# Branch-merge stage reworked: earlier release of a scratch pool, gate scaling moved to an earlier pass, and the merged result summed in DRAM by accumulating DMA

A Trainium2 kernel in Tile, reviewed for correctness before it was run.

## The reference

~~~python
import jax, jax.numpy as jnp
from jax import lax
import numpy as np
D_MODEL = 2048
BATCH = 1
SEQ = 512
DEPTH = 1
CHUNK = 64
EPS = 1e-6
RET_HEADS = 8
RET_DK = 256
RET_DV = 256
RET_QK_WIDTH = RET_HEADS * RET_DK
RET_WIDTH = RET_HEADS * RET_DV
ROPE_THETA = 10000.0
SSD_EXPAND = 2
SSD_WIDTH = SSD_EXPAND * D_MODEL
SSD_HEADDIM = 64
SSD_HEADS = SSD_WIDTH // SSD_HEADDIM
SSD_GROUPS = 8
SSD_HPG = SSD_HEADS // SSD_GROUPS
SSD_STATE = 128
SSD_CONV = 4
SSD_CONV_DIM = SSD_WIDTH + 2 * SSD_GROUPS * SSD_STATE
DT_MIN = 0.001
DT_MAX = 0.1
SPLITS = (RET_QK_WIDTH, RET_QK_WIDTH, RET_WIDTH, RET_WIDTH,
          SSD_WIDTH, SSD_CONV_DIM, SSD_HEADS, D_MODEL, D_MODEL)
IN_PROJ_DIM = sum(SPLITS)
kernel_name = "retention_ssd_gated_hybrid"
f32 = jnp.float32
def rmsnorm(x, w):
    xf = x.astype(f32)
    y = xf * lax.rsqrt(jnp.mean(xf * xf, axis=-1, keepdims=True) + EPS)
    return (y * w.astype(f32)).astype(x.dtype)
def to_chunks(t):
    b, s = t.shape[0], t.shape[1]
    return jnp.moveaxis(t.reshape((b, s // CHUNK, CHUNK) + t.shape[2:]), 1, 0)
def from_chunks(t):
    t = jnp.moveaxis(t, 0, 1)
    return t.reshape((t.shape[0], t.shape[1] * t.shape[2]) + t.shape[3:])
def rope(t, positions):
    half = t.shape[-1] // 2
    inv_freq = ROPE_THETA ** (-jnp.arange(half, dtype=f32) / half)
    ang = positions.astype(f32)[..., None] * inv_freq
    cos, sin = jnp.cos(ang)[:, :, None, :], jnp.sin(ang)[:, :, None, :]
    t1, t2 = t[..., :half], t[..., half:]
    return jnp.concatenate([t1 * cos - t2 * sin, t2 * cos + t1 * sin], axis=-1)
def retention(q, k, v, positions):
    b, s, _ = q.shape
    q = rope(q.reshape(b, s, RET_HEADS, RET_DK).astype(f32), positions)
    k = rope(k.reshape(b, s, RET_HEADS, RET_DK).astype(f32), positions) * (RET_DK ** -0.5)
    v = v.reshape(b, s, RET_HEADS, RET_DV).astype(f32)
    log_gamma = jnp.log1p(-(2.0 ** (-5.0 - jnp.arange(RET_HEADS, dtype=f32))))
    idx = jnp.arange(CHUNK, dtype=f32)
    intra = jnp.exp(jnp.abs(idx[:, None] - idx[None, :]) * log_gamma[:, None, None])
    q_decay = jnp.exp((idx[:, None] + 1.0) * log_gamma[None, :])[None, :, :, None]
    k_decay = jnp.exp((CHUNK - 1.0 - idx[:, None]) * log_gamma[None, :])[None, :, :, None]
    chunk_decay = jnp.exp(CHUNK * log_gamma)[None, :, None, None]
    def step(state, inp):
        qc, kc, vc = inp
        scores = jnp.einsum('blhd,bshd->bhls', qc, kc) * intra
        y = jnp.einsum('bhls,bshv->blhv', scores, vc)
        y = y + jnp.einsum('blhd,bhdv->blhv', qc, state) * q_decay
        state = state * chunk_decay + jnp.einsum('bshd,bshv->bhdv', kc * k_decay, vc)
        return state, y
    state0 = jnp.zeros((b, RET_HEADS, RET_DK, RET_DV), f32)
    _, y = lax.scan(step, state0, (to_chunks(q), to_chunks(k), to_chunks(v)))
    y = from_chunks(y)
    mu = jnp.mean(y, axis=-1, keepdims=True)
    var = jnp.mean(jnp.square(y - mu), axis=-1, keepdims=True)
    y = (y - mu) * lax.rsqrt(var + EPS)
    return y.reshape(b, s, RET_WIDTH)
def ssd(xbc, dt_raw, conv_w, conv_b, dt_bias, a_log, d_skip):
    b, s, _ = xbc.shape
    xbc = lax.conv_general_dilated(
        xbc.astype(f32), conv_w.astype(f32)[:, None, :], window_strides=(1,),
        padding=[(SSD_CONV - 1, 0)], dimension_numbers=('NWC', 'WIO', 'NWC'),
        feature_group_count=SSD_CONV_DIM) + conv_b.astype(f32)
    xbc = jax.nn.silu(xbc)
    gn = SSD_GROUPS * SSD_STATE
    xs = xbc[..., :SSD_WIDTH].reshape(b, s, SSD_GROUPS, SSD_HPG, SSD_HEADDIM)
    bm = xbc[..., SSD_WIDTH:SSD_WIDTH + gn].reshape(b, s, SSD_GROUPS, SSD_STATE)
    cm = xbc[..., SSD_WIDTH + gn:].reshape(b, s, SSD_GROUPS, SSD_STATE)
    dt = jax.nn.softplus(dt_raw.astype(f32) + dt_bias.astype(f32)).reshape(b, s, SSD_GROUPS, SSD_HPG)
    a = dt * (-jnp.exp(a_log.astype(f32))).reshape(SSD_GROUPS, SSD_HPG)
    xdt = xs * dt[..., None]
    causal = jnp.tril(jnp.ones((CHUNK, CHUNK), dtype=bool))[None, :, :, None, None]
    def step(state, inp):
        xc, bc, cc, ac = inp
        acum = jnp.cumsum(ac, axis=1)
        seg = acum[:, :, None] - acum[:, None, :]
        decay = jnp.exp(jnp.where(causal, seg, -jnp.inf))
        cb = jnp.einsum('blgn,bsgn->blsg', cc, bc)
        y = jnp.einsum('blsg,blsgh,bsghp->blghp', cb, decay, xc)
        y = y + jnp.einsum('blgn,bghpn->blghp', cc, state) * jnp.exp(acum)[..., None]
        tail = jnp.exp(acum[:, -1:] - acum)
        state = (state * jnp.exp(acum[:, -1])[..., None, None]
                 + jnp.einsum('bsgn,bsgh,bsghp->bghpn', bc, tail, xc))
        return state, y
    state0 = jnp.zeros((b, SSD_GROUPS, SSD_HPG, SSD_HEADDIM, SSD_STATE), f32)
    _, y = lax.scan(step, state0, (to_chunks(xdt), to_chunks(bm), to_chunks(cm), to_chunks(a)))
    y = from_chunks(y) + d_skip.astype(f32).reshape(SSD_GROUPS, SSD_HPG)[..., None] * xs
    return y.reshape(b, s, SSD_WIDTH)
def setup_inputs(seed: int = 0) -> dict:
    key = jax.random.key(seed)
    ks = jax.random.split(key, 16)
    x = jax.random.normal(ks[0], (BATCH, SEQ, D_MODEL), f32)
    offset = jax.random.randint(ks[1], (BATCH, 1), 0, 100000, dtype=jnp.int32)
    positions = offset + jnp.arange(SEQ, dtype=jnp.int32)[None, :]
    norm1_w = 1.0 + 0.02 * jax.random.normal(ks[2], (DEPTH, D_MODEL), f32)
    w_in = jax.random.normal(ks[3], (DEPTH, D_MODEL, IN_PROJ_DIM), f32) * D_MODEL ** -0.5
    conv_w = jax.random.normal(ks[4], (DEPTH, SSD_CONV, SSD_CONV_DIM), f32) * SSD_CONV ** -0.5
    conv_b = 0.01 * jax.random.normal(ks[5], (DEPTH, SSD_CONV_DIM), f32)
    u = jax.random.uniform(ks[6], (DEPTH, SSD_HEADS), f32)
    dt0 = jnp.exp(u * (np.log(DT_MAX) - np.log(DT_MIN)) + np.log(DT_MIN))
    dt_bias = dt0 + jnp.log(-jnp.expm1(-dt0))
    a_log = jnp.log(jax.random.uniform(ks[7], (DEPTH, SSD_HEADS), f32, minval=1.0, maxval=16.0))
    d_skip = 1.0 + 0.1 * jax.random.normal(ks[8], (DEPTH, SSD_HEADS), f32)
    ssd_norm_w = 1.0 + 0.02 * jax.random.normal(ks[9], (DEPTH, SSD_WIDTH), f32)
    w_br_ret = jax.random.normal(ks[10], (DEPTH, RET_WIDTH, D_MODEL), f32) * RET_WIDTH ** -0.5
    w_br_ssd = jax.random.normal(ks[11], (DEPTH, SSD_WIDTH, D_MODEL), f32) * SSD_WIDTH ** -0.5
    w_out = jax.random.normal(ks[12], (DEPTH, D_MODEL, D_MODEL), f32) * D_MODEL ** -0.5
    norm_f_w = 1.0 + 0.02 * jax.random.normal(ks[13], (D_MODEL,), f32)
    return {"x": x, "positions": positions, "norm1_w": norm1_w, "w_in": w_in,
            "conv_w": conv_w, "conv_b": conv_b, "dt_bias": dt_bias, "a_log": a_log,
            "d_skip": d_skip, "ssd_norm_w": ssd_norm_w, "w_br_ret": w_br_ret,
            "w_br_ssd": w_br_ssd, "w_out": w_out, "norm_f_w": norm_f_w}
def reference(x, positions, norm1_w, w_in, conv_w, conv_b, dt_bias, a_log, d_skip,
              ssd_norm_w, w_br_ret, w_br_ssd, w_out, norm_f_w):
    offsets = [int(o) for o in np.cumsum(SPLITS)[:-1]]
    for l in range(DEPTH):
        h = rmsnorm(x, norm1_w[l])
        proj = jnp.einsum('bsd,de->bse', h, w_in[l])
        q, k, v, g_ret, z, xbc, dt_raw, gate_r, gate_s = jnp.split(proj, offsets, axis=-1)
        y_r = (retention(q, k, v, positions) * jax.nn.silu(g_ret.astype(f32))).astype(x.dtype)
        y_s = ssd(xbc, dt_raw, conv_w[l], conv_b[l], dt_bias[l], a_log[l], d_skip[l])
        y_s = rmsnorm((y_s * jax.nn.silu(z.astype(f32))).astype(x.dtype), ssd_norm_w[l])
        p_r = jnp.einsum('bse,ed->bsd', y_r, w_br_ret[l])
        p_s = jnp.einsum('bse,ed->bsd', y_s, w_br_ssd[l])
        merged = jax.nn.sigmoid(gate_r) * p_r + jax.nn.sigmoid(gate_s) * p_s
        x = x + jnp.einsum('bsd,de->bse', merged, w_out[l])
    return rmsnorm(x, norm_f_w)
_drawn_inputs = setup_inputs
def setup_inputs(seed=0):
    import zlib
    import numpy as np
    out = dict(_drawn_inputs(seed))
    spreads = {}
    factors = {'norm1_w': 2.998,
     'conv_b': 8.0,
     'ssd_norm_w': 59.582,
     'norm_f_w': 21.271,
     'd_skip': 59.602}
    for name, (base, spread) in spreads.items():
        noise = np.random.default_rng([zlib.crc32(name.encode()), seed]).standard_normal(out[name].shape)
        drawn = base * np.exp(spread * noise) if base else spread * noise
        out[name] = __import__('jax').numpy.asarray(drawn.astype(out[name].dtype))
    for name, factor in factors.items():
        out[name] = (out[name] * factor).astype(out[name].dtype)
    return out
~~~

## The kernel before

This version passed the check below.

~~~python
import math
import numpy as np
import concourse.bass as bass
import concourse.tile as tile
from concourse import mybir
F32 = mybir.dt.float32
F32R = mybir.dt.float32r
I32 = mybir.dt.int32
AF = mybir.ActivationFunctionType
ALU = mybir.AluOpType
PSUM = bass.MemoryType.PSUM
DRAM = bass.MemoryType.DRAM
P = 128
T = 512
TB = T // P
D = 2048
KD = D // P
NH = 8
DK = 256
SH = 64
SW = 4096
NG = 8
EPS = 1e-6
QO, KO, VO, GO = 0, 2048, 4096, 6144
ZO, XO, BO, CO = 8192, 12288, 16384, 17408
DTO, GRO, GSO = 18432, 18496, 20544
C_ID, C_TRI, C_ONE, C_FREQ, C_END = 0, 128, 256, 384, 386
def _parts_of_inverse_two_pi():
    digits = 0.15915494309189533576888376337251436203445964574045644874766734405889
    from fractions import Fraction
    def atan_inv(n, bits):
        one = 1 << bits
        term = one // n
        total, k, sign = term, 1, 1
        while term:
            term //= n * n
            k += 2
            sign = -sign
            total += sign * (term // k)
        return total
    bits = 240
    pi = 4 * (4 * atan_inv(5, bits) - atan_inv(239, bits))
    inv = Fraction(1 << bits, 2 * pi)
    assert abs(float(inv) - digits) < 1e-15
    parts = []
    for i in range(5):
        step = Fraction(1, 1 << (14 + 12 * i))
        n = inv // step
        parts.append(float(n * step))
        inv -= n * step
    return parts
def constants():
    c = np.zeros((P, C_END), np.float32)
    c[:, C_ID:C_ID + P] = np.eye(P)
    c[:, C_TRI:C_TRI + P] = np.triu(np.ones((P, P)))
    c[:, C_ONE:C_ONE + P] = 1.0
    c[:, C_FREQ] = (10000.0 ** (-np.arange(128, dtype=np.float64) / 128)).astype(np.float32)
    j, x = np.arange(P)[:, None], np.arange(T)[None, :]
    decay = np.zeros((NH, P, T), np.float64)
    for h in range(NH):
        lg = math.log1p(-(2.0 ** (-5.0 - h)))
        decay[h] = np.exp(lg * np.abs(x - j)) / 16.0
        decay[h][(j >= 64) & (x < 64)] = 0.0
    return c, decay.astype(np.float32)
SEVEN = (((0, 0, 1, 0), (1, 0, 3, 2), (1, 1, 0, 5)),
         ((2, 0, 5, 3), (2, 1, 4, 4)),
         ((3, 0, 6, 1), (3, 1, 2, 6)))
ALL, A1, A2 = slice(0, 2), slice(0, 4, 3), slice(1, 3)
FOUR = (((0, ALL, 1, A1),), ((1, ALL, 3, A2),), ((2, ALL, 0, A1),), ((3, ALL, 2, A2),))
PASSES = ((((0, 0, 1, 0), (0, 1, 0, 0)), ((1, 0, 3, 2), (1, 1, 2, 2))),
          (((2, 0, 1, 3), (2, 0, 3, 1), (2, 1, 0, 3), (2, 1, 2, 1)),))
NP = KD // 2
LAST = 3
FB, HB, LB = 3, 7, 6
PLAIN2 = (0, 7)
PLAIN_Q, PLAIN_K, PLAIN_V, PLAIN_G = (0,), (0,), (0,), ()
PLAIN_B, PLAIN_X, PLAIN_Z, PLAIN_M = (), (0,), (), (15,)
PRIO = 30
class InOrder:
    def __init__(self, tc, engine):
        self.tc, self.engine, self.last = tc, engine, None
    def __getattr__(self, name):
        def call(*args, **kw):
            ins = getattr(self.engine, name)(*args, **kw).ins
            if self.last is not None:
                self.tc.add_manual_dep(
                    ins, self.last,
                    mybir.DependencyInfo(mybir.DependencyClass.NoSync, mybir.DependencyReason.DATA),
                    reason="order of issue")
            self.last = ins.name
        return call
def hybrid_block(tc, A, out):
    nc = tc.nc
    PE, ACT, DVE, POOL, SP = nc.tensor, nc.scalar, nc.vector, nc.gpsimd, nc.sync
    from contextlib import ExitStack
    ctx = ExitStack()
    cst = ctx.enter_context(tc.tile_pool(name="cst", bufs=1))
    hp = ctx.enter_context(tc.tile_pool(name="hp", bufs=1))
    wp = ctx.enter_context(tc.tile_pool(name="wp", bufs=1))
    op = ctx.enter_context(tc.tile_pool(name="op", bufs=2))
    dp = ctx.enter_context(tc.tile_pool(name="dp", bufs=1, space=DRAM))
    acc = ctx.enter_context(tc.tile_pool(name="acc", bufs=1, space=PSUM))
    att = ctx.enter_context(tc.tile_pool(name="att", bufs=4, space=PSUM))
    w_in, w_r, w_s, w_o = A["w_in"][0], A["w_br_ret"][0], A["w_br_ssd"][0], A["w_out"][0]
    def att_tile():
        return att.tile([P, T], F32, name="att")
    def split(dst_hi, dst_lo, src):
        ACT.copy(dst_hi, src)
        DVE.tensor_tensor(dst_lo, src, dst_hi.bitcast(F32), op=ALU.subtract)
    X, R = [None] * NP, [None] * NP
    def raw_tile(i):
        R[i] = hp.tile([P, 6, 256], F32, name=f"r{i}", tag=f"b{i}")
        return R[i][:, 0:4, :].rearrange("p (r h) t -> p r (h t)", r=2)
    def high(k, x):
        return X[k][0][:, x, :] if isinstance(x, slice) or x < 4 else X[k][1][:, x - 4, :]
    def low(k, x):
        if isinstance(x, slice):
            return X[k][0][:, x.start + 4:x.stop + 4:x.step, :]
        return X[k][0][:, x + 4, :] if x < 4 else X[k][1][:, x - 1, :]
    def first_half(i, DVE=DVE, ACT=ACT):
        f, t = R[i], hp.tile([P, 8, 256], F32R, name=f"a{i}", tag=f"a{i}")
        X[i] = [t, None]
        DVE.tensor_tensor(f[:, 4, :], f[:, 0, :], f[:, 1, :], op=ALU.subtract)
        ACT.copy(t[:, 0:4, :], f[:, 1:5, :])
        yield
        DVE.tensor_tensor(t[:, 4:8, :], f[:, 1:5, :], t[:, 0:4, :].bitcast(F32), op=ALU.subtract)
        yield
    def second_half(i, g, DVE=DVE, ACT=ACT):
        f = R[i]
        DVE.tensor_tensor(g[:, 0:2, :], f[:, 0:5:4, :], f[:, 2:3, :].to_broadcast([P, 2, 256]), op=ALU.add)
        DVE.tensor_tensor(g[:, 2, :], f[:, 3, :], g[:, 1, :], op=ALU.subtract)
        t = X[i][1] = hp.tile([P, 6, 256], F32R, name=f"b{i}", tag=f"b{i}")
        ACT.copy(t[:, 0:3, :], g)
        yield
        DVE.tensor_tensor(t[:, 3:6, :], g, t[:, 0:3, :].bitcast(F32), op=ALU.subtract)
        yield
    def second_halves(room):
        for i in range(NP):
            list(second_half(i, room[i % 2]))
    def pair_rows(f):
        return f[:, 0:4, :].rearrange("p (r h) t -> p r (h t)", r=2)
    def rows(src, i):
        return src[i * 256:(i + 1) * 256, :].rearrange("(r p) t -> p r t", p=P)
    def load_operands(src, n=NP):
        for i in range(NP):
            if i < n:
                SP.dma_start(out=raw_tile(i), in_=rows(src, i))
            list(first_half(i))
    def products(parts, pt, groups, PE=PE, after=None):
        started, ws = set(), []
        plain = groups is not SEVEN
        n = 4 if plain else 7
        def go(k, p):
            b, half, w, x = p
            hi, lo = ws[k]
            xh, xl = high(k, x), low(k, x)
            wh, wl = hi[:, w, :], lo[:, w, :]
            o = pt[b][:, half, :]
            PE.matmul(o, wh, xh, start=b not in started, stop=False, skip_group_check=True)
            PE.matmul(o, wh, xl, start=False, stop=False, skip_group_check=True)
            PE.matmul(o, wl, xh, start=False, stop=(k == NP - 1), skip_group_check=True)
            started.add(b)
        for k in range(NP):
            with tc.high_priority(offset=PRIO):
                if k % 2 == 0:
                    f2 = wp.tile([P, 2, 7, P], F32, name="wf", bufs=FB)
                    for m in range(2):
                        c = 0
                        v = pair_rows(f2[:, m])
                        for ap in parts:
                            w = ap.shape[-1]
                            SP.dma_start(out=v[:, :, c:c + w], in_=rows(ap, k + m))
                            c += w
                    if not plain:
                        DVE.tensor_tensor(f2[:, :, 4:6, :], f2[:, :, 1:3, :],
                                          f2[:, :, 0:1, :].to_broadcast([P, 2, 2, P]), op=ALU.subtract)
                        DVE.tensor_tensor(f2[:, :, 0, :], f2[:, :, 2, :], f2[:, :, 4, :], op=ALU.add)
                        DVE.tensor_tensor(f2[:, :, 6, :], f2[:, :, 3, :], f2[:, :, 0, :], op=ALU.subtract)
                f = f2[:, k % 2]
                hi = wp.tile([P, 7, P], F32R, name="whi", bufs=HB)
                lo = wp.tile([P, 7, P], F32R, name="wlo", bufs=LB)
                split(hi[:, :n, :], lo[:, :n, :], f[:, :n, :])
            ws.append((hi, lo))
            if k < NP - LAST:
                for g in groups:
                    for p in g:
                        go(k, p)
            if after and k == 1:
                after()
        for g in groups:
            for k in range(NP - LAST, NP):
                for p in g:
                    go(k, p)
    def unit(parts, alt=False, plain=False):
        if alt:
            pt = [att_tile().rearrange("p (h t) -> p h t", h=2) for b in range(4)]
        else:
            pt = [acc.tile([P, 2, 256], F32, name=f"pb{b}") for b in range(4)]
        products(parts, pt, FOUR if plain else SEVEN)
        o = op.tile([P, 4, 256], F32, name="o")
        with tc.high_priority():
            if plain:
                for c in range(2):
                    ACT.copy(o[:, 2 * c:2 * c + 2, :], pt[2 * c][:, 0:1, :].to_broadcast([P, 2, 256]))
                    DVE.tensor_tensor(o[:, 2 * c, :], pt[2 * c][:, 1, :], o[:, 2 * c, :], op=ALU.add)
                    DVE.tensor_tensor(o[:, 2 * c:2 * c + 2, :], pt[2 * c + 1], o[:, 2 * c:2 * c + 2, :], op=ALU.add)
            else:
                p1, u = o[:, 0, :], o[:, 0:4:3, :]
                ACT.copy(p1, pt[0][:, 0, :])
                DVE.tensor_tensor(o[:, 1:3, :], pt[1], p1[:, None, :].to_broadcast([P, 2, 256]), op=ALU.add)
                DVE.tensor_tensor(u, o[:, 2:3, :].to_broadcast([P, 2, 256]), pt[2], op=ALU.subtract)
                DVE.tensor_tensor(o[:, 2, :], o[:, 0, :], pt[2][:, 1, :], op=ALU.subtract)
                DVE.tensor_tensor(u, pt[3], u, op=ALU.add)
        flat = o.rearrange("p s t -> p (s t)")
        return flat[:, 512:], flat[:, :512]
    cc = cst.tile([P, C_END], F32, name="cc")
    ident, tri, ones = (cc[:, c:c + P] for c in (C_ID, C_TRI, C_ONE))
    freq = cc[:, C_FREQ:C_FREQ + 1]
    nw = cst.tile([P, KD], F32, name="nw")
    SP.dma_start(out=nw, in_=A["norm1_w"])
    mhalf = cst.tile([P, TB], F32, name="mhalf")
    POOL.memset(mhalf, -0.5)
    rstd = cst.tile([P, TB], F32, name="rstd")
    R1 = cst.tile([P, T], F32, name="R1")
    yr_d = dp.tile([D, T], F32, name="yr_d")
    ys_d = dp.tile([SW, T], F32, name="ys_d")
    gr_d = dp.tile([D, T], F32, name="gr_d")
    gs_d = dp.tile([D, T], F32, name="gs_d")
    ps_d = dp.tile([D, T], F32, name="ps_d")
    m_d = dp.tile([D, T], F32, name="m_d")
    mm_d = dp.tile([D, T], F32, name="mm_d")
    A_d = dp.tile([SH, T], F32, name="A_d")
    E_d = dp.tile([SH, T], F32, name="E_d")
    eps = cst.tile([P, 1], F32, name="eps")
    POOL.memset(eps, EPS)
    def inverse_root(dst, ps, y, z, n, DVE=DVE, ACT=ACT):
        ACT.activation(y, ps, AF.Abs_reciprocal_sqrt, scale=1.0 / n, bias=eps)
        DVE.tensor_scalar(z, ps, 1.0 / n, EPS, op0=ALU.mult, op1=ALU.add)
        DVE.tensor_tensor(dst, y, y, op=ALU.mult)
        DVE.scalar_tensor_tensor(dst, dst, -0.5, z, op0=ALU.mult, op1=ALU.mult)
        DVE.scalar_tensor_tensor(dst, dst, 1.5, y, op0=ALU.add, op1=ALU.mult)
    bg_ctx = ExitStack()
    bg = bg_ctx.enter_context(tc.tile_pool(name="bg", bufs=1))
    def room(tag):
        return bg.tile([P, 8, 256], F32, name=tag, tag=tag)
    sst_ctx = ExitStack()
    sst = sst_ctx.enter_context(tc.tile_pool(name="sst", bufs=1)).tile([P, 4, TB, SH], F32, name="sst")
    dt, At, tail, cd = (sst[:, i] for i in range(4))
    fm = sst[:, 0:2].rearrange("p a b c -> p (a b c)")
    rope_ctx = ExitStack()
    rope = rope_ctx.enter_context(tc.tile_pool(name="rope", bufs=1))
    cosR = rope.tile([P, T], F32, name="cosR")
    sinR = rope.tile([P, T], F32, name="sinR")
    def rotary_tables(x, fr, DVE):
        turn, a1, a2, ki = (x[:, i, :] for i in range(4))
        pos_i, ki = turn.bitcast(I32), ki.bitcast(I32)
        yield DVE.tensor_copy(fr, pos_i)
        yield DVE.tensor_scalar(fr, fr, freq, None, op0=ALU.mult)
        yield DVE.tensor_copy(a1.bitcast(F32R), fr)
        yield DVE.tensor_tensor(a2, fr, a1, op=ALU.subtract)
        c = _parts_of_inverse_two_pi()
        def wrap():
            yield DVE.tensor_copy(ki, turn)
            yield DVE.tensor_tensor(turn, turn, ki, op=ALU.subtract)
        first = True
        for a, cs in ((a1, c[:3]), (a2, c[:2])):
            for v in cs:
                dst = turn if first else fr
                yield DVE.tensor_scalar(ki, a, v, None, op0=ALU.mult)
                yield DVE.scalar_tensor_tensor(dst, a, v, ki, op0=ALU.mult, op1=ALU.subtract)
                if not first:
                    yield DVE.tensor_tensor(turn, turn, fr, op=ALU.add)
                    yield from wrap()
                first = False
        for a, cs in ((a1, c[3:]), (a2, c[2:4])):
            for v in cs:
                yield DVE.scalar_tensor_tensor(turn, a, v, turn, op0=ALU.mult, op1=ALU.add)
        yield from wrap()
        yield DVE.tensor_scalar(turn, turn, 0.49999997, -0.49999997, op0=ALU.min, op1=ALU.max)
        two_pi = 2.0 * math.pi
        ACT.activation(sinR, turn, AF.Sin, scale=two_pi)
        DVE.tensor_scalar(fr, turn, -1.0, None, op0=ALU.mult)
        DVE.tensor_tensor(fr, fr, turn, op=ALU.max)
        DVE.tensor_scalar(fr, fr, -1.0, 0.25, op0=ALU.mult, op1=ALU.add)
        ACT.activation(cosR, fr, AF.Sin, scale=two_pi)
        yield None
    pe, act, dve = (InOrder(tc, e) for e in (PE, ACT, DVE))
    early = [hp.tile([P, 8 * 256], F32, name=f"e{i}", tag=f"a{i}") for i in range(NP)]
    raw = [raw_tile(i) for i in range(NP)]
    wdt = early[7][:, :2 * T].rearrange("p (k c) -> p k c", k=KD)
    rooms = room("A8"), room("B8")
    angles = rooms[1].rearrange("p (n h) t -> p n (h t)", h=2)
    act.dma_start(out=angles[:, 0, :].bitcast(I32), in_=A["positions"].partition_broadcast(P))
    for i in range(NP):
        SP.dma_start(out=raw[i], in_=rows(A["xT"], i))
        if i == 0:
            SP.dma_start(out=cc, in_=A["consts"])
    steps = rotary_tables(angles, rooms[0][:, 6:8, :].rearrange("p h t -> p (h t)"), dve)
    def step(n):
        for _ in range(n):
            next(steps, None)
    act.activation(rstd[:, :1], eps, AF.Abs_reciprocal_sqrt)
    step(1)
    ps = att_tile()
    for i in range(NP):
        x, y = raw[i], early[i][:, 2 * T:].rearrange("p (r t) -> p r t", r=2)
        if i < NP - 1:
            act.activation(y, x, AF.Square)
            dve.tensor_tensor(y[:, 0, :], y[:, 0, :], y[:, 1, :], op=ALU.add)
            pe.matmul(ps, ones, y[:, 0, :], start=(i == 0), stop=False)
            if i:
                step(1)
            if i == 4:
                act.dma_start(out=wdt, in_=w_in[:, DTO:DTO + SH].rearrange("(k p) c -> p k c", p=P))
        else:
            for r in range(2):
                act.activation(y[:, r, :], x[:, r, :], AF.Square)
                pe.matmul(ps, ones, y[:, r, :], start=False, stop=(r == 1))
    dve.tensor_tensor(wdt, wdt, nw[:, :, None].to_broadcast([P, KD, SH]), op=ALU.mult)
    inverse_root(R1, ps, early[1][:, :T], early[2][:, :T], D, dve, act)
    pdt = att_tile()
    for k in range(KD):
        pe.matmul(pdt[k % 2 * SH:(k % 2 + 1) * SH, :], wdt[:, k, :], raw[k // 2][:, k % 2, :],
                  start=(k < 2), stop=(k >= KD - 2))
    ACT.copy(fm, pdt)
    pr = att_tile()
    for tb in range(TB):
        pe.matmul(pr[:, 2 * tb:2 * tb + 2], R1[:, tb * P:(tb + 1) * P], ident[:, :2], start=True, stop=True)
    DVE.tensor_copy(rstd, pr[:, 0:2 * TB:2])
    def normalized(i):
        for r in range(2):
            x, k = raw[i][:, r, :], 2 * i + r
            dve.scalar_tensor_tensor(x, x, nw[:, k:k + 1], R1, op0=ALU.mult, op1=ALU.mult)
        yield from first_half(i, dve, act)
    ahead = [normalized(i) for i in range(NP)]
    next(ahead[0])
    for i in range(NP):
        if i + 1 < NP:
            next(ahead[i + 1])
        next(ahead[i])
    def step_sizes(v, pool):
        u, w, s, s2 = (v[:, i, :].rearrange("p (c h) -> p c h", c=TB) for i in range(4))
        dtb = pool.tile([P, SH], F32, name="dtb")
        SP.dma_start(out=dtb, in_=A["dt_bias"].partition_broadcast(P))
        na = pool.tile([P, SH], F32, name="na")
        SP.dma_start(out=na, in_=A["a_log"].partition_broadcast(P))
        ACT.activation(na, na, AF.Exp)
        pt = att_tile()
        for tb in range(TB):
            for n in range(2):
                PE.matmul(pt[:, tb * SH:(tb + 1) * SH], fm[:, tb * P:(tb + 1) * P], ident[:, n * SH:(n + 1) * SH],
                          start=(n == 0), stop=(n == 1))
        for tb in range(TB):
            DVE.scalar_tensor_tensor(u[:, tb, :], pt[:, tb * SH:(tb + 1) * SH], rstd[:, tb:tb + 1], dtb,
                                     op0=ALU.mult, op1=ALU.add)
        DVE.tensor_scalar(w, u, -1.0, None, op0=ALU.mult)
        DVE.tensor_tensor(w, w, u, op=ALU.min)
        ACT.activation(w, w, AF.Exp)
        DVE.tensor_scalar(s, w, 2.0, None, op0=ALU.add)
        DVE.reciprocal(s, s)
        DVE.tensor_tensor(s, s, w, op=ALU.mult)
        DVE.tensor_tensor(s2, s, s, op=ALU.mult)
        DVE.tensor_scalar(w, s2, 2.0 / 17, 2.0 / 15, op0=ALU.mult, op1=ALU.add)
        for n in (13, 11, 9, 7, 5, 3):
            DVE.tensor_tensor(w, w, s2, op=ALU.mult)
            DVE.tensor_scalar(w, w, 2.0 / n, None, op0=ALU.add)
        DVE.tensor_tensor(w, w, s2, op=ALU.mult)
        DVE.tensor_tensor(w, w, s, op=ALU.mult)
        DVE.scalar_tensor_tensor(w, s, 2.0, w, op0=ALU.mult, op1=ALU.add)
        DVE.scalar_tensor_tensor(dt, u, 0.0, w, op0=ALU.max, op1=ALU.add)
        a = w
        for tb in range(TB):
            DVE.scalar_tensor_tensor(a[:, tb, :], dt[:, tb, :], -1.0, na, op0=ALU.mult, op1=ALU.mult)
        av = a.rearrange("p c h -> p (c h)")
        pa = att_tile()
        PE.matmul(pa[:, :TB * SH], tri, av, start=True, stop=True)
        DVE.tensor_copy(At.rearrange("p c h -> p (c h)"), pa[:, :TB * SH])
        pl = att_tile()
        PE.matmul(pl[:, :TB * SH], ones, av, start=True, stop=True)
        DVE.tensor_tensor(tail.rearrange("p c h -> p (c h)"), pl[:, :TB * SH],
                          At.rearrange("p c h -> p (c h)"), op=ALU.subtract)
        ACT.activation(tail, tail, AF.Exp)
        ACT.activation(cd.rearrange("p c h -> p (c h)"), pl[:, :TB * SH], AF.Exp)
        pf = att_tile()
        for tb in range(TB):
            PE.transpose(pf[:SH, tb * P:(tb + 1) * P], At[:, tb, :], ident)
        Af = R1[:SH, :]
        DVE.tensor_copy(Af, pf[:SH, :])
        Ef = v[:SH, 0:2, :].rearrange("p a b -> p (a b)")
        ACT.dma_start(out=A_d, in_=Af)
        ACT.activation(Ef, pf[:SH, :], AF.Exp)
        ACT.dma_start(out=E_d, in_=Ef)
    with tc.tile_pool(name="ret", bufs=1) as rp:
        vs, qk = rooms
        v, sg = vs[:, 0:4, :], vs[:, 4:8, :].rearrange("p (i h) t -> p i (h t)", i=2)
        qk = qk.rearrange("p (n i h) t -> p n i (h t)", n=2, i=2)
        for h in range(NH):
            dec = sg[:, 0, :]
            SP.dma_start(out=dec, in_=A["decay"][h])
            c = h * DK
            def cols(o):
                return [w_in[:, o + c:o + c + DK]]
            def rotate(off, r):
                p1, p2 = unit(cols(off), plain=h in (PLAIN_Q if off == QO else PLAIN_K))
                DVE.tensor_tensor(r[:, 0, :], p1, cosR, op=ALU.mult)
                DVE.tensor_tensor(r[:, 1, :], p2, cosR, op=ALU.mult)
                DVE.tensor_tensor(p2, p2, sinR, op=ALU.mult)
                DVE.tensor_tensor(r[:, 0, :], r[:, 0, :], p2, op=ALU.subtract)
                DVE.tensor_tensor(p1, p1, sinR, op=ALU.mult)
                DVE.tensor_tensor(r[:, 1, :], r[:, 1, :], p1, op=ALU.add)
                return r
            def values():
                for i, x in enumerate(unit(cols(VO), plain=h in PLAIN_V)):
                    ps = att_tile()
                    for tb in range(TB):
                        sl = slice(tb * P, (tb + 1) * P)
                        PE.transpose(ps[:, sl], x[:, sl], ident)
                    ACT.copy(v[:, :, i * P:(i + 1) * P], ps.rearrange("p (b e) -> p b e", b=TB))
            def gate():
                for i, x in enumerate(unit(cols(GO), plain=h in PLAIN_G)):
                    ACT.activation(sg[:, i, :], x, AF.Silu)
            if h == 0:
                values()
                gs = rp.tile([P, 2, 3, 256], F32, name="g", tag="g")
                ahead = [second_half(i, gs[:, i % 2], dve) for i in range(NP)]
                next(ahead[0])
                for i in range(NP):
                    if i + 1 < NP:
                        next(ahead[i + 1])
                    next(ahead[i])
                    step(4)
                step(99)
            q = rotate(QO, qk[:, 0])
            k = rotate(KO, qk[:, 1])
            pt = []
            pts = rp.tile([P, 10 * P], F32, name="pts", tag="g")
            for sb in range(TB):
                n = T - sb * P
                ps = att_tile()
                for i in range(2):
                    PE.matmul(ps[:, :n], k[:, i, sb * P:(sb + 1) * P], q[:, i, sb * P:], start=(i == 0), stop=(i == 1))
                t = pts[:, (4 * sb - sb * (sb - 1) // 2) * P:][:, :n]
                DVE.tensor_tensor(t, ps[:, :n], dec[:, :n], op=ALU.mult)
                pt.append(t)
            if h:
                values()
            gate()
            mv = rp.tile([P, TB, 2], F32, name="mv")
            rs = rp.tile([P, TB], F32, name="rs")
            yT = [att_tile(), att_tile()]
            for lb in range(TB):
                ps = att_tile()
                for sb in range(lb + 1):
                    PE.matmul(ps[:, :DK], pt[sb][:, (lb - sb) * P:(lb - sb + 1) * P], v[:, sb, :],
                              start=(sb == 0), stop=(sb == lb))
                stt = rp.tile([P, 6], F32, name="stt", bufs=2)
                DVE.bn_stats(stt, ps[:, :DK])
                DVE.bn_aggr(mv[:, lb, :], stt)
                DVE.tensor_scalar(rs[:, lb:lb + 1], mv[:, lb, 1:2], EPS, None, op0=ALU.add)
                POOL.tensor_tensor(rs[:, lb:lb + 1], rs[:, lb:lb + 1], mhalf[:, :1], op=ALU.pow)
                yn = rp.tile([P, DK], F32, name="yn")
                DVE.scalar_tensor_tensor(mv[:, lb, 1:2], mv[:, lb, 0:1], -1.0, rs[:, lb:lb + 1],
                                         op0=ALU.mult, op1=ALU.mult)
                ACT.activation(yn, ps[:, :DK], AF.Identity, scale=rs[:, lb:lb + 1], bias=mv[:, lb, 1:2])
                for i in range(2):
                    PE.transpose(yT[i][:, lb * P:(lb + 1) * P], yn[:, i * P:(i + 1) * P], ident)
            for i in range(2):
                DVE.tensor_tensor(sg[:, i, :], yT[i], sg[:, i, :], op=ALU.mult)
            ACT.dma_start(out=rows(yr_d, h), in_=sg)
            if h == 0:
                step_sizes(v, rp)
    rope_ctx.close()
    with tc.tile_pool(name="ssd", bufs=1) as sp:
        cw = sp.tile([P, 48, 5], F32, name="cw")
        SP.dma_start(out=cw, in_=A["conv"])
        dsk = sp.tile([P, 32], F32, name="dsk")
        SP.dma_start(out=dsk, in_=A["dskip"])
        sq = R1
        sn = sp.tile([P, 32], F32, name="sn")
        SP.dma_start(out=sn, in_=A["ssd_norm_w"])
        g8 = room("A8").rearrange("p (n h) t -> p n (h t)", n=4)
        x8 = room("B8").rearrange("p (n h) t -> p n (h t)", n=4)
        Bt, Ct = g8[:, 0], g8[:, 1]
        Bk, CB = (g8[:, i].rearrange("p (c n) -> p c n", c=TB) for i in (2, 3))
        xs, sz = (x8[:, 0], x8[:, 1]), (x8[:, 2], x8[:, 3])
        def conv(x, j, dst):
            ACT.activation(dst, x, AF.Identity, scale=cw[:, j, 3:4], bias=cw[:, j, 4:5])
            for i in (2, 1, 0):
                s = 3 - i
                DVE.scalar_tensor_tensor(dst[:, s:], x[:, :T - s], cw[:, j, i:i + 1], dst[:, s:],
                                         op0=ALU.mult, op1=ALU.add)
            ACT.activation(dst, dst, AF.Silu)
        def gates(off, dst, i):
            w = w_in[:, off + i * 256:off + (i + 1) * 256]
            for e, x in enumerate(unit([w], plain=(2 * i + (off == GSO)) in PLAIN_M)):
                ACT.activation(x, x, AF.Sigmoid)
                ACT.dma_start(out=dst[(2 * i + e) * P:(2 * i + e + 1) * P, :], in_=x)
        todo = [(o, d, i) for i in range(NG) for o, d in ((GRO, gr_d), (GSO, gs_d))]
        for g in range(NG):
            xb, xc = unit([w_in[:, o + g * P:o + (g + 1) * P] for o in (BO, CO)], plain=g in PLAIN_B)
            conv(xb, 32 + g, Bt)
            conv(xc, 40 + g, Ct)
            ps = att_tile()
            for c in range(TB):
                PE.transpose(ps[:, c * P:(c + 1) * P], Bt[:, c * P:(c + 1) * P], ident)
            ACT.copy(Bk.rearrange("p c n -> p (c n)"), ps)
            ps = att_tile()
            for c in range(TB):
                sl = slice(c * P, (c + 1) * P)
                PE.matmul(ps[:, sl], Bt[:, sl], Ct[:, sl], start=True, stop=True)
            DVE.tensor_tensor(CB, ps.rearrange("p (c l) -> p c l", c=TB),
                              tri[:, None, :].to_broadcast([P, TB, P]), op=ALU.mult)
            for jj in range(2):
                j0 = g * 4 + jj * 2
                for e, x in enumerate(unit([w_in[:, XO + j0 * P:XO + (j0 + 2) * P]], plain=jj in PLAIN_X)):
                    conv(x, j0 + e, xs[e])
                for e, x in enumerate(unit([w_in[:, ZO + j0 * P:ZO + (j0 + 2) * P]], plain=jj in PLAIN_Z)):
                    ACT.activation(sz[e], x, AF.Silu)
                for e in range(2):
                    j = j0 + e
                    h0 = 2 * j
                    hs = slice(h0, h0 + 2)
                    y = xs[e]
                    E = sp.tile([P, T - P], F32, name="E")
                    for i in range(2):
                        SP.dma_start(out=E[i * 64:(i + 1) * 64, :], in_=E_d[h0 + i, P:].partition_broadcast(64))
                    ps = att_tile()
                    for c in range(TB):
                        PE.transpose(ps[:, c * P:(c + 1) * P], y[:, c * P:(c + 1) * P], ident)
                    xd = sp.tile([P, TB, 2, 64], F32, name="xd")
                    DVE.tensor_tensor(xd, ps.rearrange("p (c i d) -> p c i d", c=TB, i=2),
                                      dt[:, :, hs, None].to_broadcast([P, TB, 2, 64]), op=ALU.mult)
                    xl = sp.tile([P, TB - 1, 2, 64], F32, name="xl")
                    POOL.tensor_tensor(xl, xd[:, :TB - 1], tail[:, :TB - 1, hs, None].to_broadcast([P, TB - 1, 2, 64]),
                                       op=ALU.mult)
                    ps = att_tile()
                    for c in range(TB - 1):
                        PE.matmul(ps[:, c * P:(c + 1) * P], Bk[:, c, :], xl[:, c].rearrange("p i d -> p (i d)"),
                                  start=True, stop=True)
                    S = sp.tile([P, TB - 1, P], F32, name="S")
                    ACT.copy(S[:, 0, :], ps[:, :P])
                    for c in range(1, TB - 1):
                        for i in range(2):
                            d = slice(i * 64, (i + 1) * 64)
                            DVE.scalar_tensor_tensor(S[:, c, d], S[:, c - 1, d], cd[:, c, h0 + i:h0 + i + 1],
                                                     ps[:, c * P + i * 64:c * P + (i + 1) * 64],
                                                     op0=ALU.mult, op1=ALU.add)
                    pi = att_tile()
                    L = sp.tile([P, 2, TB, P], F32, name="L")
                    SP.dma_start(out=L.rearrange("p i c l -> p i (c l)"),
                                 in_=A_d[hs, :].partition_broadcast(P))
                    for i in range(2):
                        for c in range(TB):
                            ACT.activation(L[:, i, c, :], L[:, i, c, :], AF.Relu, scale=-1.0,
                                           bias=At[:, c, h0 + i:h0 + i + 1])
                    ACT.activation(L, L, AF.Exp, scale=-1.0)
                    DVE.tensor_tensor(L, L, CB[:, None].to_broadcast([P, 2, TB, P]), op=ALU.mult)
                    for c in range(TB):
                        for i in range(2):
                            PE.matmul(pi[i * 64:(i + 1) * 64, c * P:(c + 1) * P], xd[:, c, i, :], L[:, i, c, :],
                                      start=True, stop=True)
                    pe = att_tile()
                    for c in range(1, TB):
                        PE.matmul(pe[:, c * P:(c + 1) * P], S[:, c - 1, :], Ct[:, c * P:(c + 1) * P],
                                  start=True, stop=True)
                    DVE.scalar_tensor_tensor(y, y, dsk[:, j:j + 1], pi, op0=ALU.mult, op1=ALU.add)
                    DVE.tensor_tensor(E, pe[:, P:], E, op=ALU.mult)
                    DVE.tensor_tensor(y[:, P:], y[:, P:], E, op=ALU.add)
                    DVE.tensor_tensor(y, y, sz[e], op=ALU.mult)
                    if j == 0:
                        ACT.activation(sq, y, AF.Square)
                    else:
                        ACT.activation(sz[e], y, AF.Square)
                        POOL.tensor_tensor(sq, sq, sz[e], op=ALU.add)
                    ACT.activation(y, y, AF.Identity, scale=sn[:, j:j + 1])
                    ACT.dma_start(out=ys_d[j * P:(j + 1) * P, :], in_=y)
                if g or jj:
                    gates(*todo.pop(0))
        gates(*todo.pop(0))
    sst_ctx.close()
    with tc.tile_pool(name="br", bufs=1) as bp:
        def rtile(src, j, t=None):
            if t is None:
                t = bp.tile([P, T], F32, name="f", tag="f", bufs=4)
            SP.dma_start(out=t, in_=src[j * P:(j + 1) * P, :])
            return t
        load_operands(yr_d)
        for i in range(NP):
            if i == 1:
                second_halves([bp.tile([P, 3, 256], F32, name="g", bufs=2) for n in range(2)])
            for e, x in enumerate(unit([w_r[:, i * 256:(i + 1) * 256]], i % 2, i in PLAIN2)):
                j = 2 * i + e
                t = rtile(gr_d, j)
                DVE.tensor_tensor(t, t, x, op=ALU.mult)
                ACT.dma_start(out=m_d[j * P:(j + 1) * P, :], in_=t)
        R2 = R1
        ps = att_tile()
        PE.matmul(ps, ones, R1, start=True, stop=True)
        inverse_root(R2, ps, *(bp.tile([P, T], F32, name="f", tag="f", bufs=4) for i in range(2)), SW)
        load_operands(ys_d[:D, :])
        for i in range(NP):
            if i == 1:
                second_halves([bp.tile([P, 3, 256], F32, name="g", bufs=2) for n in range(2)])
            for e, x in enumerate(unit([w_s[:D, i * 256:(i + 1) * 256]], i % 2, i in PLAIN2)):
                j = 2 * i + e
                ACT.dma_start(out=ps_d[j * P:(j + 1) * P, :], in_=x)
        load_operands(ys_d[D:, :])
        for i in range(NP):
            if i == 1:
                second_halves([bp.tile([P, 3, 256], F32, name="g", bufs=2) for n in range(2)])
            if i == NP - 1:
                last = raw_tile(i)
            for e, x in enumerate(unit([w_s[D:, i * 256:(i + 1) * 256]], i % 2, i in PLAIN2)):
                j = 2 * i + e
                p = rtile(ps_d, j, last[:, e, :] if i == NP - 1 else None)
                s, m = rtile(gs_d, j), rtile(m_d, j)
                POOL.tensor_tensor(s, s, R2, op=ALU.mult)
                DVE.tensor_tensor(p, p, x, op=ALU.add)
                DVE.tensor_tensor(p, p, s, op=ALU.mult)
                DVE.tensor_tensor(p, p, m, op=ALU.add)
                if i < NP - 1:
                    ACT.dma_start(out=mm_d[j * P:(j + 1) * P, :], in_=p)
        load_operands(mm_d, NP - 1)
    bg_ctx.close()
    with tc.tile_pool(name="fin", bufs=1) as fp:
        wf = fp.tile([P, KD], F32, name="wfin")
        SP.dma_start(out=wf, in_=A["norm_f_w"])
        xo = [fp.tile([P, 2, T], F32, name=f"xo{i}") for i in range(NP)]
        sq = R1
        for i in range(NP - 1):
            if i == 1:
                second_halves([xo[n].rearrange("p r (h t) -> p (r h) t", h=2)[:, 0:3, :] for n in (5, 6)])
            t = xo[i]
            SP.dma_start(out=t, in_=rows(A["xT"], i))
            for e, x in enumerate(unit([w_o[:, i * 256:(i + 1) * 256]], i % 2, i in PLAIN2)):
                j = 2 * i + e
                DVE.tensor_tensor(t[:, e, :], t[:, e, :], x, op=ALU.add)
                if j == 0:
                    ACT.activation(sq, t[:, e, :], AF.Square)
                else:
                    ACT.activation(x, t[:, e, :], AF.Square)
                    POOL.tensor_tensor(sq, sq, x, op=ALU.add)
                ACT.activation(t[:, e, :], t[:, e, :], AF.Identity, scale=wf[:, j:j + 1])
        t = xo[NP - 1]
        for e in range(2):
            j = KD - 1 - e
            SP.dma_start(out=t[:, e, :], in_=A["xT"][j * P:(j + 1) * P, :])
        pt = [acc.tile([P, 2, 256], F32, name=f"pb{b}") for b in range(3)]
        pe, dve, act = (InOrder(tc, e) for e in (PE, DVE, ACT))
        halves = slice(256, T), slice(0, 256)
        ps = [att_tile()[:, :256] for h in halves]
        o = [op.tile([P, 4, 256], F32, name="o") for h in halves]
        def sums(n):
            pe.matmul(ps[n], ones, sq[:, halves[n]], start=True, stop=False)
            for e in range(2):
                pe.matmul(ps[n], ones, o[n][:, 2 + e, :], start=False, stop=e == 1)
        def finish(n):
            h = halves[n]
            Rf = R1[:, h]
            inverse_root(Rf, ps[n], o[n][:, 0, :], o[n][:, 1, :], D, dve, act)
            for i in range(NP):
                y = xo[i][:, :, h]
                if i < NP - 1:
                    dve.tensor_tensor(y, y, Rf[:, None, :].to_broadcast([P, 2, 256]), op=ALU.mult)
                    SP.dma_start(out=rows(out, i)[:, :, h], in_=y)
                else:
                    for e in range(2):
                        j = KD - 1 - e
                        dve.scalar_tensor_tensor(y[:, e, :], y[:, e, :], wf[:, j:j + 1], Rf,
                                                 op0=ALU.mult, op1=ALU.mult)
                        SP.dma_start(out=out[j * P:(j + 1) * P, h], in_=y[:, e, :])
        last_w = [w_o[:, D - 256:]]
        products(last_w, pt, PASSES[0], pe)
        t1, t0 = (t[:, :, h] for h in halves)
        act.copy(o[0][:, 0:2, :], pt[0])
        dve.tensor_tensor(t1, pt[1], t1, op=ALU.add)
        dve.tensor_tensor(t1, o[0][:, 0:2, :], t1, op=ALU.add)
        act.activation(o[0][:, 2:4, :], t1, AF.Square)
        dve.tensor_tensor(t0, o[0][:, 0:2, :], t0, op=ALU.add)
        products(last_w, pt, PASSES[1], pe, lambda: sums(0))
        finish(0)
        dve.tensor_tensor(t0, pt[2], t0, op=ALU.add)
        act.activation(o[1][:, 2:4, :], t0, AF.Square)
        sums(1)
        finish(1)
    ctx.close()
def kernel(x, positions, norm1_w, w_in, conv_w, conv_b, dt_bias, a_log, d_skip,
           ssd_norm_w, w_br_ret, w_br_ssd, w_out, norm_f_w):
    import concourse.bacc as bacc
    from concourse.bass_utils import run_bass_kernel_spmd
    def arr(a):
        return np.ascontiguousarray(np.asarray(a))
    x2 = arr(x)[0]
    consts, decay = constants()
    conv = np.concatenate([arr(conv_w)[0], arr(conv_b)], axis=0)
    ins = {
        "xT": arr(x2.T),
        "positions": arr(positions)[0],
        "norm1_w": arr(arr(norm1_w)[0].reshape(KD, P).T),
        "w_in": arr(w_in),
        "conv": arr(conv.reshape(5, 48, P).transpose(2, 1, 0)),
        "dskip": arr(np.repeat(arr(d_skip)[0], 64).reshape(32, P).T),
        "ssd_norm_w": arr(arr(ssd_norm_w)[0].reshape(32, P).T),
        "dt_bias": arr(dt_bias)[0],
        "a_log": arr(a_log)[0],
        "w_br_ret": arr(w_br_ret),
        "w_br_ssd": arr(w_br_ssd),
        "w_out": arr(w_out),
        "norm_f_w": arr(arr(norm_f_w).reshape(KD, P).T),
        "consts": consts,
        "decay": decay,
    }
    nc = bacc.Bacc("TRN2", target_bir_lowering=False, num_devices=1, dynamic_dma_scratch_size=1024)
    arrays, aps = {}, {}
    for name, a in ins.items():
        arrays[f"in_{name}_dram"] = a
        aps[name] = nc.dram_tensor(f"in_{name}_dram", a.shape, mybir.dt.from_np(a.dtype), kind="ExternalInput").ap()
    out = nc.dram_tensor("out_0_dram", (D, T), F32, kind="ExternalOutput").ap()
    with tile.TileContext(nc, schedule_with_timeline_sim=True) as tc:
        hybrid_block(tc, aps, out)
    r = run_bass_kernel_spmd(nc, [arrays], core_ids=[0])
    return arr(np.asarray(r.results[0]["out_0_dram"]).T)[None]
~~~

## The change

The merge of the retention and SSD branches is shortened in its third pass. The SSD gate is multiplied by the inverse root mean square during the second pass and written back to `gs_d`. The third pass then only adds, multiplies, and lets a DMA add the product onto `m_d`, so `mm_d` and most loads of `m_d` disappear. The 16 KiB of `bg` is released before the branch pool opens, and tag `f` grows from four slots to six for deeper prefetch.

~~~diff
--- before.py
+++ after.py
@@ -227,9 +227,8 @@
     gr_d = dp.tile([D, T], F32, name="gr_d")
     gs_d = dp.tile([D, T], F32, name="gs_d")
     ps_d = dp.tile([D, T], F32, name="ps_d")
     m_d = dp.tile([D, T], F32, name="m_d")
-    mm_d = dp.tile([D, T], F32, name="mm_d")
     A_d = dp.tile([SH, T], F32, name="A_d")
     E_d = dp.tile([SH, T], F32, name="E_d")
     eps = cst.tile([P, 1], F32, name="eps")
     POOL.memset(eps, EPS)
@@ -577,12 +576,13 @@
                 if g or jj:
                     gates(*todo.pop(0))
         gates(*todo.pop(0))
     sst_ctx.close()
+    bg_ctx.close()
     with tc.tile_pool(name="br", bufs=1) as bp:
         def rtile(src, j, t=None):
             if t is None:
-                t = bp.tile([P, T], F32, name="f", tag="f", bufs=4)
+                t = bp.tile([P, T], F32, name="f", tag="f", bufs=6)
             SP.dma_start(out=t, in_=src[j * P:(j + 1) * P, :])
             return t
         load_operands(yr_d)
         for i in range(NP):
@@ -595,16 +595,19 @@
                 ACT.dma_start(out=m_d[j * P:(j + 1) * P, :], in_=t)
         R2 = R1
         ps = att_tile()
         PE.matmul(ps, ones, R1, start=True, stop=True)
-        inverse_root(R2, ps, *(bp.tile([P, T], F32, name="f", tag="f", bufs=4) for i in range(2)), SW)
+        inverse_root(R2, ps, *(bp.tile([P, T], F32, name="f", tag="f", bufs=6) for i in range(2)), SW)
         load_operands(ys_d[:D, :])
         for i in range(NP):
             if i == 1:
                 second_halves([bp.tile([P, 3, 256], F32, name="g", bufs=2) for n in range(2)])
             for e, x in enumerate(unit([w_s[:D, i * 256:(i + 1) * 256]], i % 2, i in PLAIN2)):
                 j = 2 * i + e
                 ACT.dma_start(out=ps_d[j * P:(j + 1) * P, :], in_=x)
+                s = rtile(gs_d, j)
+                POOL.tensor_tensor(s, s, R2, op=ALU.mult)
+                ACT.dma_start(out=gs_d[j * P:(j + 1) * P, :], in_=s)
         load_operands(ys_d[D:, :])
         for i in range(NP):
             if i == 1:
                 second_halves([bp.tile([P, 3, 256], F32, name="g", bufs=2) for n in range(2)])
@@ -612,17 +615,16 @@
                 last = raw_tile(i)
             for e, x in enumerate(unit([w_s[D:, i * 256:(i + 1) * 256]], i % 2, i in PLAIN2)):
                 j = 2 * i + e
                 p = rtile(ps_d, j, last[:, e, :] if i == NP - 1 else None)
-                s, m = rtile(gs_d, j), rtile(m_d, j)
-                POOL.tensor_tensor(s, s, R2, op=ALU.mult)
+                s = rtile(gs_d, j)
                 DVE.tensor_tensor(p, p, x, op=ALU.add)
                 DVE.tensor_tensor(p, p, s, op=ALU.mult)
-                DVE.tensor_tensor(p, p, m, op=ALU.add)
                 if i < NP - 1:
-                    ACT.dma_start(out=mm_d[j * P:(j + 1) * P, :], in_=p)
-        load_operands(mm_d, NP - 1)
-    bg_ctx.close()
+                    POOL.dma_start(out=m_d[j * P:(j + 1) * P, :], in_=p, accum_op=ALU.add)
+                else:
+                    DVE.tensor_tensor(p, p, rtile(m_d, j), op=ALU.add)
+        load_operands(m_d, NP - 1)
     with tc.tile_pool(name="fin", bufs=1) as fp:
         wf = fp.tile([P, KD], F32, name="wfin")
         SP.dma_start(out=wf, in_=A["norm_f_w"])
         xo = [fp.tile([P, 2, T], F32, name=f"xo{i}") for i in range(NP)]
~~~

## The check

The check is the build for the chip, then a run in the instruction-level simulator with its race detector on. The run must end, and the outputs must be finite and agree with the reference within bounds. The ways it can end:

A. it passes
B. a data race: two accesses to the same memory (SBUF, PSUM or DRAM) that nothing orders, a PSUM bank conflict among them
C. a semaphore race: a wait that different increments can meet, or an increment or clear that is not ordered with a wait and can change what the wait sees
D. deadlock or hang: instructions wait on each other for ever, whether the build finds the cycle, the simulator stops, or the run times out
E. NaN or inf turns up in an output or on the way
F. wrong values: finite, but they differ from the reference by more than the check allows
G. a read of memory that was never written or still holds another tile's data, or an access out of bounds
H. the build refuses the kernel: no space, an operand or instruction that the hardware rules do not allow, or a check of the builder such as low-precision accumulation
I. the chip stops the program with an error

## The review, before the run

**Accumulating DMA into `m_d` (least trusted).** `POOL.dma_start(out=m_d[j * P:(j + 1) * P, :], in_=p, accum_op=ALU.add)` runs for j = 0..13, once per row block.
- The Trainium skill's "DMA: Bandwidth & Descriptors" allows accumulation only on the GpSimd path, which is the one used. Source and destination are both fp32, so no cast is involved.
- That page also warns that another access to the bytes during an accumulate loses data. Each block's earlier writer is the pass-1 `ACT.dma_start(out=m_d...)`. It overlaps the new write on the same DRAM tile, so Tile orders the pair by a completion wait even if it sees only a write after a write.
- The later reader is `load_operands(m_d, NP - 1)`, a read after write on the same tile. No two accumulates share a row.
- Pass 1 writes all 16 blocks, so no accumulate meets unwritten DRAM.

**Descriptor space.** These are the kernel's first GpSimd DMAs, and the build sets `dynamic_dma_scratch_size=1024`.
- At 16 bytes each, 1024 bytes hold 64 descriptors per ring partition.
- A [128, 512] fp32 copy has 128 runs of 2 KiB, eight per engine, plus one for completion: 9 of 64. Doubling the reads for the accumulate still leaves 17.
- A run is 512 elements, below the 2048-element limit of the inline adder.
- A stricter builder rule on this scratch is the main remaining risk.

**Blocks 14 and 15.** For `i == NP - 1` no accumulate is issued. `p` lies in `last`, and `DVE.tensor_tensor(p, p, rtile(m_d, j), op=ALU.add)` reads the pass-1 values. `load_operands` skips the load of operand 7 and splits `R[7]`, which is `last`. The b7 slot is free by then, because unit 7 is plain and reads only `X[k][0]`.

**`gs_d` rewritten in place.** In pass 2, `s = rtile(gs_d, j)` loads, POOL multiplies by `R2`, and ACT writes back the same block. The write follows the read through `s` as well as through tracking on `gs_d`. Pass 3 reads each block after that write. Each gate block is scaled exactly once.

**`R2` lifetime.** `R2 = R1` is finished by `inverse_root` before pass 2. The last POOL reads are now in pass 2. The final section's first write to `sq = R1` still waits for them.

**Pools.** Opening order is `bg`, `sst`, `rope`, with `ret` and `ssd` nested inside. Closing order is `rope`, `ssd`, `sst`, then `bg`, so the stack discipline holds. `g8`, `x8` and `rooms` are not named after the SSD section. `br` now overlaps the bytes of `bg`, and its first tiles wait for release of those tiles.

**Space.** `br` holds 6 × 2 KiB plus 2 × 3 KiB, 18 KiB, where `bg` plus the old `br` took 30 KiB. `fin` needs 32 KiB plus `wfin` from the same base as before. `xo[0]` to `xo[4]` now overlap `br`.

**Slots of `f`.** All allocations under the tag say `bufs=6`. First writes follow code order: pass-1 `t`, then `y` and `z` of `inverse_root`, then pass-2 `s`, then `p` and `s` per block. At most two or three tiles are needed together, so six slots cannot close a cycle. Each holder is released by an earlier instruction: DVE, an ACT store, or the accumulating DMA.

**Queues.** POOL holds each accumulate until DVE finishes `p`, and DVE's `p` no longer depends on a POOL multiply in that pass. SP reads blocks 0 to 13 of `m_d` later in code than pass 3. No engine waits on something queued behind itself.

**Numerics.** The product gate × R2 is the same fp32 multiply, merely stored and reloaded. The final add has the same two operands as before, now performed by the DMA. Results should match the earlier version to rounding.

**Leftovers.** No reference to `mm_d` survives. PSUM use and matmul flags are unchanged. POOL touches no PSUM.

Chances: A 82%, B 4%, C 1%, D 3%, E 1%, F 2%, G 1%, H 5%, I 1%.

Forecast: A

## The result

The version passed the check. It also gave the right result on a Trainium2 chip.

## Which parts matter

Each of these was run through the same check:

- the change without its part at lines 584 to 584 (from `t = bp.tile([P, T], F32, name="f", tag="f", bufs=4)`) of the kernel before: was refused by the build ("AssertionError: In a pool, same tags must have the same bufs, align_bytes and offset, but bufs 6 != 4 or align_bytes 32 != 32 or offset None != None for f /   line 722, in kernel: hybrid_block(tc, aps, out) /   line 599, in hybrid_block: inverse_root(R2, ps, *(bp.tile([P, T], F32, name="f", tag="f", bufs=6) for i in range(2)), SW)")
- the change without its part at lines 599 to 599 (from `inverse_root(R2, ps, *(bp.tile([P, T], F32, name="f", tag="f", bufs=4)`) of the kernel before: was refused by the build ("AssertionError: In a pool, same tags must have the same bufs, align_bytes and offset, but bufs 4 != 6 or align_bytes 32 != 32 or offset None != None for f /   line 722, in kernel: hybrid_block(tc, aps, out) /   line 599, in hybrid_block: inverse_root(R2, ps, *(bp.tile([P, T], F32, name="f", tag="f", bufs=4) for i in range(2)), SW)")

## Why

**The accumulating DMA and its rows.** For `i < NP - 1`, pass 3 issues `POOL.dma_start(out=m_d[j * P:(j + 1) * P, :], in_=p, accum_op=ALU.add)`. With `NP` equal to 8, that covers i = 0..6 and j = 0..13, one accumulate per row block.

Each block already holds the pass-1 product from `ACT.dma_start(out=m_d[j * P:(j + 1) * P, :], in_=t)`, so the read half of the accumulate meets written bytes. The reader, `load_operands(m_d, NP - 1)`, fetches 7 × 256 rows, which are the same 14 blocks. Earlier write, accumulate and later read all name one DRAM tile, so Tile orders them with waits. The run had the race detector on and passed.

The Trainium skill's "DMA: Bandwidth & Descriptors" states that only the GpSimd path accumulates, and that a write landing in the middle of an accumulate is lost. The first point is met by `POOL`, the second by disjoint rows and those waits. Two accumulates on one block in flight together, with no wait, could lose one of them (not run).

**Blocks 14 and 15.** Both sides of the branch test agree with `load_operands`. The last unit keeps `p` in `last` and takes the `else` line, `DVE.tensor_tensor(p, p, rtile(m_d, j), op=ALU.add)`. `load_operands` does not load operand 7 and splits what is in `R[7]`. Without the `else` line, those 256 rows would lack the retention term. Calling `load_operands(m_d)` with the default count would fetch pass-1 values in place of the sum (neither run).

**Writing `gs_d` in place.** Pass 2 loads a block into `s`, multiplies by `R2` and stores `s` to the same rows. The store depends on the multiply and the multiply on the load, so read precedes write. Pass 3 loads the block later in code and no longer multiplies it by `R2`. Keeping the old multiply as well would scale the gate twice (not run).

**Slots of `f`.** The tag is allocated in two places, in `rtile` and for the two scratch tiles of `inverse_root`, and both now say `bufs=6`. The two runs decide this point. With either place left at 4 the build stops with "In a pool, same tags must have the same bufs, align_bytes and offset". The edits must travel together. Whether the changed kernel needs six slots was not run.

**Early close of `bg`.** `bg_ctx.close()` moves to just after `sst_ctx.close()`. The pools opened above `bg` are closed by then, and the last uses of `A8` and `B8` are in the SSD section. The new `br` may occupy bytes whose last readers include the `ys_d` stores out of `xs[e]`. Waits on the release of the old tiles order that, as for any pool opened over a closed one.

**Numbers.** The gate product is the same fp32 multiply, stored and loaded again. The sum has the same two fp32 operands, added by the DMA in blocks 0 to 13 and by DVE in blocks 14 and 15. The check and the chip accept the result. Equality to the last bit with the earlier version is not shown.

**Not settled.** Apart from the two `bufs` edits, no part was tested by leaving it out. The pass and the chip run show that `dynamic_dma_scratch_size=1024` sufficed for these DMAs, but not by what margin. Nothing shown says whether the change is faster.

## On a chip

A simulator pass leaves open how the hardware's read, add and write of an accumulating DMA overlaps with other traffic to the same bytes, and whether GpSimd's descriptor space is ample. The skill's DMA page reports lost writes on trn2 when such accesses are not separated by a semaphore wait. Here the Trainium2 run gave the right result; how many runs that covers is not stated.

## The review in hindsight

The forecast of A was right. The deciding step was matching rows and writers for the accumulate: "Pass 1 writes all 16 blocks, so no accumulate meets unwritten DRAM", with the note that the earlier write is ordered "even if it sees only a write after a write". The line "All allocations under the tag say `bufs=6`" closed the one slip that the runs with a part left out show to be fatal at build time.

One step is weaker than it reads. "At 16 bytes each, 1024 bytes hold 64 descriptors per ring partition" takes the descriptor size from a page, but how the builder divides its scratch was assumed. The review did keep 5% on H and called a stricter rule the main remaining risk, which fits what was known. The pass and the chip run show that the space sufficed, not that the count is right.

The slot list for `f` also leaves out the two `m_d` loads of the last unit, although the paragraph on blocks 14 and 15 covers them. Six slots hold them easily, since `p` lies in `last` there.

## What to carry to other kernels

When a load, add and store become an accumulating DMA, list for each row block every plain write, every accumulate and every reader, and check that a completion wait separates each accumulate from every other access to its block. Check that any block left out of the accumulate gets its addition elsewhere and that the reader's range matches. When the slot count of a tag changes, change it at every allocation of that tag in the pool, because the build refuses a mismatch.
